# A change to a kernel

A Trainium2 kernel in Tile. Each change is traced through the code before it is run; then its result is given, and at the end why.

## The inputs

From the reference program:

~~~python
D_MODEL = 1024
BATCH = 1
SEQ = 512
DEPTH = 1
CHUNK = 64
Q_BLOCK = 128
N_MEM = 256
HEAD_DIM = 64
A_HEADS = 4
A_QK_DIM = HEAD_DIM
A_V_DIM = 2 * HEAD_DIM
B_HEADS = 8
B_DIM = HEAD_DIM
B_LEFT_CHUNKS = 8
B_BAND = B_LEFT_CHUNKS + 1
REL_CLIP = 128
C_HEADS = 4
C_DIM = 128
D_FF = 2816
ROPE_THETA = 10000.0
EPS = 1e-6
NEG = -1e30
N_BRANCH = 3
A_Q = A_HEADS * 2 * A_QK_DIM
A_V = A_HEADS * A_V_DIM
B_W = B_HEADS * B_DIM
C_W = C_HEADS * C_DIM
BRANCH_W = 512
IN_COLS = 2 * A_Q + A_V + 3 * B_W + C_W
kernel_name = "hybrid_streaming_diff_chunk_mem_layer"
_first_inputs = setup_inputs
_narrow_inputs = setup_inputs
~~~

The reference program's inputs, by name, type and shape:

~~~text
x: float32 [1, 512, 1024]
mem: float32 [1, 256, 1024]
ffn1_norm: float32 [1, 1024]
ffn1_wg: float32 [1, 1024, 2816]
ffn1_wu: float32 [1, 1024, 2816]
ffn1_wd: float32 [1, 2816, 1024]
mix_norm: float32 [1, 1024]
w_in: float32 [1, 1024, 3584]
a_q_norm: float32 [1, 64]
a_k_norm: float32 [1, 64]
a_lambda: float32 [1, 4, 64]
a_sub_norm: float32 [1, 128]
b_q_norm: float32 [1, 64]
b_k_norm: float32 [1, 64]
b_rel_bias: float32 [1, 8, 257]
mem_norm: float32 [1, 1024]
w_mem_kv: float32 [1, 1024, 1024]
c_q_norm: float32 [1, 128]
c_k_norm: float32 [1, 128]
w_gate: float32 [1, 1024, 3072]
b_gate: float32 [1, 3072]
w_branch: float32 [1, 3, 512, 1024]
w_out: float32 [1, 1024, 1024]
ffn2_norm: float32 [1, 1024]
ffn2_wg: float32 [1, 1024, 2816]
ffn2_wu: float32 [1, 1024, 2816]
ffn2_wd: float32 [1, 2816, 1024]
final_norm: float32 [1, 1024]
~~~

## The kernel

This version passes the check below.

~~~python
import math
from contextlib import ExitStack
import numpy as np
import concourse.bass as bass
import concourse.tile as tile
from concourse import mybir
from concourse.masks import make_identity
from concourse._compat import with_exitstack
F32 = mybir.dt.float32
F32R = mybir.dt.float32r
AF = mybir.ActivationFunctionType
ALU = mybir.AluOpType
AX = mybir.AxisListType
PSUM = bass.MemoryType.PSUM
P = 128
D = 1024
S = 512
NT = S // P
ND = D // P
DFF = 2816
NF = DFF // P
NM = 256
NMT = NM // P
EPS = 1e-6
NEG = -1e30
AHEAD = 600
LAMBDA_INIT = 0.8 - 0.6 * math.exp(-0.3 * 0)
C_SCALE = 128 ** -0.5
@with_exitstack
def layer_kernel(ctx: ExitStack, tc: tile.TileContext, a: dict, out: bass.AP):
    nc = tc.nc
    base = ctx.enter_context(tc.tile_pool(name="base", bufs=1))
    pp = ctx.enter_context(tc.tile_pool(name="pp", bufs=1, space=PSUM, reuse_waits="tile"))
    BANKS = {"s": 2, "g": 2, "p": 1, "o": 1, "t": 2}
    def f32(ap):
        return ap.bitcast(F32)
    def bank(tag):
        return pp.tile([P, 512], F32, tag=tag, name="ps_" + tag, bufs=BANKS[tag])
    turn = [0]
    def pair():
        tags = (("s", "s"), ("g", "g"), ("p", "o"))[turn[0] % 3]
        turn[0] += 1
        return [bank(t) for t in tags]
    def buf4k(name):
        return base.tile([P, 1024], F32, tag="raw", name=name, bufs=5)
    def split(raw, hi, lo):
        nc.scalar.copy(out=hi, in_=raw)
        nc.vector.tensor_tensor(out=lo, in0=raw, in1=f32(hi), op=ALU.subtract)
    norm_pool = [None]
    def scratch(name):
        pool, tag, bufs = norm_pool[0]
        return pool.tile([P, 1024], F32, tag=tag, name=name, bufs=bufs)
    def load(src, n):
        raw = buf4k("wraw")[:, :n]
        dst = raw
        if len(src.shape) == 3:
            dst = raw.rearrange("p (a b) -> p a b", a=src.shape[1])
        nc.sync.dma_start(out=dst, in_=src)
        return raw
    def weight(src, n, pool=None, tags=("whi", "wlo"), bufs=4):
        raw = load(src, n)
        hi, lo = ((pool or base).tile([P, 1024], F32R, tag=t, name=t, bufs=bufs)[:, :n] for t in tags)
        split(raw, hi, lo)
        return hi, lo
    def mm3(ps, st, mv, first, last):
        nc.tensor.matmul(ps, lhsT=st[0], rhs=mv[0], start=first, stop=False)
        nc.tensor.matmul(ps, lhsT=st[0], rhs=mv[1], start=False, stop=False)
        return nc.tensor.matmul(ps, lhsT=st[1], rhs=mv[0], start=False, stop=last)
    def tiny(name, n=8, bufs=4):
        return base.tile([P, 8], F32, tag="y_" + name, name=name, bufs=bufs)[:, :n]
    def rsqrt(ms, who=""):
        n = ms.shape[-1]
        rs = tiny("rs" + who, n)
        nc.gpsimd.tensor_tensor(out=rs, in0=ms, in1=mhalf[:, :n], op=ALU.pow)
        return rs
    def rsqrt_mean(ss, n, inv, who):
        ms = tiny("ms" + who, n)
        nc.vector.tensor_scalar(out=ms, in0=ss, scalar1=inv, scalar2=EPS, op0=ALU.mult, op1=ALU.add)
        return rsqrt(ms, who)
    def load_gain(name):
        g = scratch("gain")
        nc.sync.dma_start(out=g, in_=a[name].partition_broadcast(P))
        return g
    def square_half(src, dump, ss):
        nc.scalar.activation(out=dump, in_=src, func=AF.Square, scale=1.0 / 32.0, accum_out=ss)
    def norm_half(xn, src, rs, gain, dh):
        d = slice(dh * 512, dh * 512 + 512)
        nc.vector.scalar_tensor_tensor(out=xn[:, d], in0=src[:, d], scalar=rs, in1=gain[:, d],
                                       op0=ALU.mult, op1=ALU.mult)
    def transpose_half(xn, hh, hl, t, dh):
        ps = bank("t")
        for k in range(4):
            c = (dh * 4 + k) * P
            nc.tensor.transpose(ps[:, k * P:(k + 1) * P], xn[:, c:c + P], ident)
        cols = slice(t * P, (t + 1) * P)
        split(ps.rearrange("p (k t) -> p k t", k=4), hh[:, dh * 4:dh * 4 + 4, cols], hl[:, dh * 4:dh * 4 + 4, cols])
    def norm_T(src, ss, gain, h, t):
        ms = tiny("ms", 1)
        nc.vector.tensor_scalar(out=ms, in0=ss[:, 0:1], scalar1=EPS, scalar2=ss[:, 1:2], op0=ALU.add, op1=ALU.add)
        rs = rsqrt(ms)
        xn = scratch("xn")
        for dh in range(2):
            norm_half(xn, src, rs, gain, dh)
            transpose_half(xn, h[0], h[1], t, dh)
    def rows_T(src, gain, h, t):
        ss = tiny("ss", 2)
        dump = scratch("sq")
        for dh in range(2):
            d = slice(dh * 512, dh * 512 + 512)
            square_half(src[:, d], dump[:, d], ss[:, dh:dh + 1])
        norm_T(src, ss, gain, h, t)
    def new_hT():
        hh = base.tile([P, ND, S], F32R, tag="hh", name="hh")
        hl = base.tile([P, ND, S], F32R, tag="hl", name="hl")
        return hh, hl
    memp = tc.tile_pool(name="memp", bufs=1, reuse_waits="tile")
    mem_pool = memp.__enter__()
    norm_pool[0] = (mem_pool, "norm", 3)
    x_dram = nc.dram_tensor("x_mid", (S, D), F32, kind="Internal").ap()
    x_sb = base.tile([P, NT, D], F32, tag="xy", name="x_sb")
    x_v = a["x"].rearrange("(t p) d -> p t d", p=P)
    for t in range(NT):
        nc.sync.dma_start(out=x_sb[:, t, :], in_=x_v[:, t, :])
        if t == 0:
            gain1 = load_gain("ffn1_norm")
    ident = base.tile([P, P], F32, name="ident")
    make_identity(nc, ident)
    identr = base.tile([P, P], F32R, name="identr")
    nc.vector.tensor_copy(out=identr, in_=ident)
    mhalf = base.tile([P, 8], F32, name="mhalf")
    nc.vector.memset(mhalf, -0.5)
    def add_product(x_sb, stat, nk, w, scale, after=None, rest_tags=None):
        chunks = [(k, min(2, nk - k)) for k in range(0, nk, 2)]
        ntail = 3
        sss = {}
        for dh in range(2):
            d = slice(dh * 512, dh * 512 + 512)
            acc = pair() + pair()
            def chunk(c, *where):
                k0, n = c
                src = w[k0 * P:(k0 + n) * P, d].rearrange("(k p) d -> p k d", p=P)
                return weight(src, n * 512, *where)
            def mms(t, c, wc):
                k0, n = c
                for k in range(n):
                    mm3(acc[t], stat(k0 + k, t), (wc[0][:, k * 512:k * 512 + 512], wc[1][:, k * 512:k * 512 + 512]),
                        k0 + k == 0, k0 + k == nk - 1)
            for c in chunks[:-ntail]:
                wc = chunk(c)
                for t in range(NT):
                    mms(t, c, wc)
            where = [(base, rest_tags, 2)] * 2 + [()] if rest_tags else [()] * ntail
            rest = [(c, chunk(c, *wh)) for c, wh in zip(chunks[-ntail:], where)]
            for t in range(NT):
                for c, wc in rest:
                    mms(t, c, wc)
                nc.vector.scalar_tensor_tensor(out=x_sb[:, t, d], in0=acc[t], scalar=scale, in1=x_sb[:, t, d],
                                               op0=ALU.mult, op1=ALU.add)
                if after:
                    if dh == 0:
                        sss[t] = tiny("sst", 2)
                    square_half(x_sb[:, t, d], acc[t], sss[t][:, dh:dh + 1])
                    if dh == 1:
                        after(t, sss[t])
    def ffn(pre, x_sb, h, after, between=None):
        w1 = a[pre + "_w1"]
        wd = a[pre + "_wd"]
        hh, hl = h
        nf = NF // 2
        with tc.tile_pool(name=pre, bufs=1, reuse_waits="tile") as fp:
            for half in range(2):
                f0 = half * nf
                gt = []
                def up_mm(ps, w, c0, c1):
                    for k in range(ND):
                        o = slice(k * P, (k + 1) * P)
                        mm3(ps[:, c0:c1], (w[0][:, o], w[1][:, o]), (hh[:, k, c0:c1], hl[:, k, c0:c1]),
                            k == 0, k == ND - 1)
                def finish(ps_g, ps_u):
                    sg = fp.tile([P, S], F32, tag="sg", name="sg", bufs=2)
                    nc.scalar.activation(out=sg, in_=ps_g, func=AF.Silu)
                    pr = fp.tile([P, S], F32, tag="pr", name="pr", bufs=2)
                    nc.vector.tensor_tensor(out=pr, in0=sg, in1=ps_u, op=ALU.mult)
                    gh = fp.tile([P, S], F32R, tag="gh", name="gh", bufs=nf)
                    gl = fp.tile([P, S], F32R, tag="gl", name="gl", bufs=nf)
                    split(pr, gh, gl)
                    gt.append((gh, gl))
                ft = 0
                while ft < nf:
                    group = 2 if half == 0 and ft == 0 else 1
                    ws, pss = [], []
                    for i in range(group):
                        ws.append([weight(w1[f0 + ft + i, j], 1024) for j in range(2)])
                        pss.append(pair())
                    for c0, c1 in [(0, 256), (256, 512)] if group == 2 else [(0, 512)]:
                        for i in range(group):
                            for j in range(2):
                                up_mm(pss[i][j], ws[i][j], c0, c1)
                    for i in range(group):
                        finish(*pss[i])
                    ft += group
                def stat(k, t):
                    return tuple(g[:, t * P:(t + 1) * P] for g in gt[k])
                add_product(x_sb, stat, nf, wd[f0 * P:(f0 + nf) * P, :], 0.5, after if half else None)
                if half == 0 and between:
                    between()
    mT = [mem_pool.tile([P, ND, NM], F32R, name=n) for n in ("mh", "ml")]
    def mem_rows():
        gain = load_gain("mem_norm")
        for t in range(NMT):
            mt = scratch("mt")
            nc.sync.dma_start(out=mt, in_=a["mem"][t * P:(t + 1) * P, :])
            rows_T(mt, gain, mT, t)
    h1 = new_hT()
    for t in range(NT):
        rows_T(x_sb[:, t, :], gain1, h1, t)
    mix_in = {}
    def row_mix(t, ss):
        if t == 0:
            mix_in["g"] = load_gain("mix_norm")
            mix_in["h"] = new_hT()
        norm_T(x_sb[:, t, :], ss, mix_in["g"], mix_in["h"], t)
        nc.sync.dma_start(out=x_dram[t * P:(t + 1) * P, :], in_=x_sb[:, t, :])
    ffn("ffn1", x_sb, h1, row_mix, between=mem_rows)
    h2 = mix_in["h"]
    def heads(ap, n):
        return ap.rearrange("p (h d) -> p h d", h=n)
    def rows_product(acc, actT, w, c0, **where):
        for c in range(4):
            wc = weight(w[c * 256:(c + 1) * 256, c0:c0 + 512].rearrange("(k p) n -> p k n", p=P), 1024, **where)
            for t, ps in enumerate(acc):
                for j in range(2):
                    k, o = 2 * c + j, slice(j * 512, j * 512 + 512)
                    mm3(ps, tuple(m[:, k, t * P:(t + 1) * P] for m in actT), (wc[0][:, o], wc[1][:, o]),
                        k == 0, k == ND - 1)
        return acc
    def head_norm(src, dst, sq):
        nh, hd = src.shape[1], src.shape[2]
        nc.scalar.activation(out=sq, in_=src, func=AF.Square)
        ss = tiny("hss", nh)
        nc.vector.tensor_reduce(out=ss, in_=sq, axis=AX.X, op=ALU.add)
        rs = rsqrt_mean(ss, nh, 1.0 / hd, "h")
        nc.vector.tensor_tensor(out=dst, in0=src, in1=rs.unsqueeze(2).broadcast_to([P, nh, hd]), op=ALU.mult)
    def norm4(ps, yn, sq, gain):
        head_norm(heads(ps, 4), heads(yn, 4), heads(sq, 4))
        v = heads(yn, 4)
        nc.vector.tensor_tensor(out=v, in0=v, in1=gain.unsqueeze(1).broadcast_to([P, 4, 128]), op=ALU.mult)
        return yn
    def heads_T(yn, dst, cols):
        ps = bank("t")
        for h in range(4):
            nc.tensor.transpose(ps[:, h * P:(h + 1) * P], yn[:, h * P:(h + 1) * P], ident)
        split(heads(ps, 4), dst[0][:, :, cols], dst[1][:, :, cols])
    mem_w = dict(pool=mem_pool, tags=("mwh", "mwl"), bufs=2)
    gck = mem_pool.tile([P, P], F32, name="gck")
    nc.sync.dma_start(out=gck, in_=a["c_k_norm"].partition_broadcast(P))
    mkT = [base.tile([P, 4, NM], F32R, tag="w4", name=n, bufs=2) for n in ("mkh", "mkl")]
    mk_ps = rows_product([bank("s") for _ in range(NMT)], mT, a["w_mem_kv"], 0, **mem_w)
    for t in range(NMT):
        yn = mem_pool.tile([P, 512], F32, tag="mk", name="mk", bufs=3)
        sq = mem_pool.tile([P, 512], F32, tag="mk", name="mksq", bufs=3)
        heads_T(norm4(mk_ps[t], yn, sq, gck), mkT, slice(t * P, (t + 1) * P))
    cq_ps = rows_product([bank(t) for t in ("p", "o", "g", "g")], h2, a["w_in"], 3072)
    mv_ps = rows_product([bank("s") for _ in range(NMT)], mT, a["w_mem_kv"], 512, **mem_w)
    mv = base.tile([P, NMT, 512], F32, tag="kx", name="mv", bufs=2)
    for t in range(NMT):
        nc.scalar.copy(out=mv[:, t, :], in_=mv_ps[t])
    memp.__exit__(None, None, None)
    norm_pool[0] = (base, "raw", 5)
    y_sb = base.tile([P, ND, S], F32, tag="xy", name="y_sb")
    mix = tc.tile_pool(name="mix", bufs=1, reuse_waits="tile")
    mp = mix.__enter__()
    def bcast(name, src, n):
        g = mp.tile([P, n], F32, name=name)
        nc.sync.dma_start(out=g, in_=src.partition_broadcast(P))
        return g
    gcq = bcast("gcq", a["c_q_norm"], 128)
    gsub = bcast("gsub", a["a_sub_norm"], 128)
    nc.vector.tensor_scalar(out=gsub, in0=gsub, scalar1=1.0 - LAMBDA_INIT, scalar2=None, op0=ALU.mult)
    gb = mp.tile([P, 2, 64], F32, name="gb")
    ga = mp.tile([P, 2, 64], F32, name="ga")
    for g, pre in ((ga, "a"), (gb, "b")):
        nc.sync.dma_start(out=g[:, 0, :], in_=a[pre + "_q_norm"].partition_broadcast(P))
        nc.sync.dma_start(out=g[:, 1, :], in_=a[pre + "_k_norm"].partition_broadcast(P))
        nc.vector.tensor_scalar(out=g[:, 0, :], in0=g[:, 0, :], scalar1=0.125, scalar2=None, op0=ALU.mult)
    cg = mp.tile([P, NT, 2, 64], F32, name="cg")
    sg = mp.tile([P, NT, 2, 64], F32, name="sg")
    rope = a["rope"].rearrange("(t p) c j -> p t c j", p=P)
    for c in range(2):
        nc.sync.dma_start(out=cg[:, :, c, :], in_=rope[:, :, 0, :])
        nc.sync.dma_start(out=sg[:, :, c, :], in_=rope[:, :, 1, :])
        nc.gpsimd.tensor_tensor(out=cg[:, :, c, :], in0=cg[:, :, c, :],
                                in1=ga[:, c, :].unsqueeze(1).broadcast_to([P, NT, 64]), op=ALU.mult)
        for hf in range(2):
            o, i = slice(hf * 32, hf * 32 + 32), slice(32 - hf * 32, 64 - hf * 32)
            nc.gpsimd.tensor_tensor(out=sg[:, :, c, o], in0=sg[:, :, c, o],
                                    in1=ga[:, c, i].unsqueeze(1).broadcast_to([P, NT, 32]), op=ALU.mult)
    la = mp.tile([P, 2, 2, 64], F32, tag="y2", name="la", bufs=2)
    nc.sync.dma_start(out=la, in_=a["a_lambda"].rearrange("(u v) d -> u v d", u=2).partition_broadcast(P))
    lp = mp.tile([P, 2, 64], F32, tag="yb", name="lp", bufs=2)
    nc.vector.tensor_tensor(out=lp, in0=la[:, :, 0, :], in1=la[:, :, 1, :], op=ALU.mult)
    le = mp.tile([P, 4], F32, name="le")
    nc.vector.tensor_reduce(out=le[:, 0:2], in_=lp, axis=AX.X, op=ALU.add)
    nc.scalar.activation(out=le[:, 0:2], in_=le[:, 0:2], func=AF.Exp)
    nlam = le[:, 2:3]
    nc.vector.tensor_scalar(out=nlam, in0=le[:, 1:2], scalar1=-LAMBDA_INIT, scalar2=le[:, 0:1],
                            op0=ALU.add, op1=ALU.subtract)
    hb = mp.tile([P, 24], F32, name="hb")
    with nc.allow_non_contiguous_dma(reason="3072 words, once"):
        nc.sync.dma_start(out=hb, in_=a["b_gate"].rearrange("(n p) -> p n", p=P))
    nc.vector.tensor_scalar(out=hb, in0=hb, scalar1=0.5, scalar2=None, op0=ALU.mult)
    def p_tile(name):
        return mp.tile([P, 512], F32, tag="p", name=name, bufs=4)
    def pT_tile(name):
        return mp.tile([P, 512], F32, tag="pT", name=name, bufs=2)
    def proj_rows(ps, chunks, t, n):
        cols = slice(t * P, (t + 1) * P)
        for k in range(ND):
            w = chunks[k // 2]
            o = slice((k % 2) * n, (k % 2) * n + n)
            mm3(ps[:, :n], (h2[0][:, k, cols], h2[1][:, k, cols]), (w[0][:, o], w[1][:, o]), k == 0, k == ND - 1)
            yield
    def new_oT(name):
        return (mp.tile([P, 4, S], F32R, tag="oh", name=name + "h", bufs=2),
                mp.tile([P, 4, S], F32R, tag="ol", name=name + "l", bufs=2))
    def p_transposed(pt, n):
        ps = bank("t")
        for j in range(n):
            nc.tensor.transpose(ps[:, j * P:(j + 1) * P], pt[:, j * P:(j + 1) * P], ident)
        pT = pT_tile("pT")
        nc.scalar.copy(out=pT[:, :n * P], in_=ps[:, :n * P])
        return pT
    class MemStep:
        cq = new_oT("cq")
        def __init__(self, i):
            self.i = i
            self.qs = slice(i * P, (i + 1) * P)
        def proj(self):
            yn = mp.tile([P, 512], F32, tag="fh" if self.i < 2 else "fl", name="yn", bufs=2)
            sq = mp.tile([P, 512], F32, tag="gt", name="sq", bufs=2)
            self.yn = norm4(cq_ps[self.i], yn, sq, gcq)
        def qt(self):
            heads_T(self.yn, self.cq, self.qs)
        def sc(self):
            qs = self.qs
            self.sum = tiny("sum", 4)
            self.pts = []
            for hp in range(2):
                s_ps = bank("s")
                sv = heads(s_ps, 2)
                for j in range(2):
                    h = 2 * hp + j
                    mm3(sv[:, j, :], tuple(v[:, h, qs] for v in self.cq), (mkT[0][:, h, :], mkT[1][:, h, :]), True, True)
                nm = tiny("nm", 2)
                nc.vector.tensor_reduce(out=nm, in_=sv, axis=AX.X, op=ALU.max, negate=True)
                nc.vector.tensor_scalar(out=nm, in0=nm, scalar1=C_SCALE, scalar2=None, op0=ALU.mult)
                pt = p_tile("p")
                for j in range(2):
                    h = 2 * hp + j
                    nc.scalar.activation(out=heads(pt, 2)[:, j, :], in_=sv[:, j, :], func=AF.Exp, scale=C_SCALE,
                                         bias=nm[:, j:j + 1], accum_out=self.sum[:, h:h + 1])
                self.pts.append(pt)
        def pt(self):
            self.pT = [p_transposed(pt, 4) for pt in self.pts]
        def pv(self):
            self.o = bank("g")
            for hp, pT in enumerate(self.pT):
                for j in range(4):
                    h, m = 2 * hp + j // NMT, j % NMT
                    hs = slice(h * P, (h + 1) * P)
                    nc.tensor.matmul(self.o[:, hs], lhsT=pT[:, j * P:(j + 1) * P], rhs=mv[:, m, hs],
                                     start=m == 0, stop=m == NMT - 1)
            nc.vector.reciprocal(out=self.sum, in_=self.sum)
            self.ot_sb = mp.tile([P, 512], F32, tag="fl", name="ot", bufs=2)
            nc.vector.tensor_tensor(out=heads(self.ot_sb, 4), in0=heads(self.o, 4),
                                    in1=self.sum.unsqueeze(2).broadcast_to([P, 4, P]), op=ALU.mult)
        def ot(self):
            ps = bank("t")
            for h in range(4):
                nc.tensor.transpose(ps[:, h * P:(h + 1) * P], self.ot_sb[:, h * P:(h + 1) * P], ident)
            split(heads(ps, 4), oc[0][:, :, self.qs], oc[1][:, :, self.qs])
    class Unit:
        def __init__(self, u, oT):
            self.u, self.isa, self.oT = u, u < 4, oT
            self.ws = None
        def start(self):
            self.ws = [weight(a["w_u"][self.u, c], 768) for c in range(4)]
            self.qk = mp.tile([P, 4, S], F32R, tag="qk", name="qk", bufs=2)
            self.kx = base.tile([P, 2, S], F32R, tag="kx", name="kx", bufs=2)
            self.v = mp.tile([P, NT, P], F32, tag="vt", name="vt", bufs=2)
            if not self.isa:
                self.wb = base.tile([P, 2, 512], F32, tag="w4", name="wb", bufs=2)
                for c in range(2):
                    nc.sync.dma_start(out=self.wb[:, c, :], in_=a["relb"][(self.u - 4) * 2 + c])
                nc.gpsimd.memset(self.wb[0:64, :, 448:512], NEG)
    class UnitStep:
        def __init__(self, unit, i):
            self.un, self.i = unit, i
            self.qs = slice(i * P, (i + 1) * P)
        def proj(self):
            un, t = self.un, self.i
            if t == 0:
                un.start()
            ps = bank("p")
            yield from proj_rows(ps, un.ws, t, 384)
            with tc.high_priority(offset=AHEAD):
                x = heads(ps[:, 0:256], 4)
                sq = mp.tile([P, 4, 64], F32, tag="squ", name="squ", bufs=2)
                nc.scalar.activation(out=sq, in_=x, func=AF.Square)
                nc.scalar.copy(out=un.v[:, t, :], in_=ps[:, 256:384])
                ss = tiny("hss", 4)
                nc.vector.tensor_reduce(out=ss, in_=sq, axis=AX.X, op=ALU.add)
                rs = rsqrt_mean(ss, 4, 1.0 / 64, "h")
                y2 = mp.tile([P, 4, 64], F32, tag="y2", name="y2", bufs=2)
                xq, y2q = (v.rearrange("p (g c) d -> p g c d", g=2) for v in (x, y2))
                def rep(tab):
                    return tab.unsqueeze(2).broadcast_to([P, 2, 2, tab.shape[-1]])
                if un.isa:
                    yb = mp.tile([P, 4, 64], F32, tag="yb", name="yb", bufs=2)
                    ybq = yb.rearrange("p (g c) d -> p g c d", g=2)
                    for hf in range(2):
                        o, i = slice(hf * 32, hf * 32 + 32), slice(32 - hf * 32, 64 - hf * 32)
                        nc.vector.tensor_tensor(out=ybq[:, :, :, o], in0=xq[:, :, :, i], in1=rep(sg[:, t, :, o]),
                                                op=ALU.mult)
                    nc.vector.tensor_tensor(out=y2q, in0=xq, in1=rep(cg[:, t, :, :]), op=ALU.mult)
                    nc.vector.tensor_tensor(out=y2, in0=y2, in1=yb, op=ALU.add)
                else:
                    nc.vector.tensor_tensor(out=y2q, in0=xq, in1=rep(gb), op=ALU.mult)
                nc.vector.tensor_tensor(out=y2, in0=y2, in1=rs.unsqueeze(2).broadcast_to([P, 4, 64]), op=ALU.mult)
                hl = mp.tile([P, 4, 3, 64], F32R, tag="hl3", name="hl3", bufs=2)
                nc.scalar.copy(out=hl[:, :, 0, :], in_=y2)
                nc.vector.tensor_tensor(out=hl[:, :, 1, :], in0=y2, in1=f32(hl[:, :, 0, :]), op=ALU.subtract)
                nc.scalar.copy(out=hl[:, 2:4, 2, :], in_=y2[:, 2:4, :])
            self.hl = hl
        def qt(self):
            un, hl, qs = self.un, self.hl, self.qs
            p1 = bank("t")
            for c in range(4):
                nc.tensor.transpose(p1[:, c * P:(c + 1) * P].bitcast(F32R),
                                    hl[:, c, 0:2, :].rearrange("p a b -> p (a b)"), identr)
            nc.scalar.copy(out=un.qk[:, :, qs], in_=heads(p1, 4))
            p2 = bank("t")
            for c in range(2):
                nc.tensor.transpose(p2[:, c * P:(c + 1) * P].bitcast(F32R),
                                    hl[:, 2 + c, 1:3, :].rearrange("p a b -> p (a b)"), identr)
            nc.vector.tensor_copy(out=un.kx[:, :, qs], in_=heads(p2[:, 0:256], 2))
        def sc(self):
            un, i, qs = self.un, self.i, self.qs
            nk = (i + 1) * P
            self.pts = []
            self.sum = tiny("sum", 2)
            for c in range(2):
                s_ps = bank("s")
                q = un.qk[:, c, qs]
                for j, k in enumerate((un.qk[:, 2 + c, :nk], un.kx[:, c, :nk])):
                    out_ = s_ps[:, :nk]
                    if i == 0:
                        k, out_ = k.unsqueeze(1).broadcast_to([P, 2, P]), heads(s_ps[:, :256], 2)
                    nc.tensor.matmul(out_, lhsT=q, rhs=k, start=j == 0, stop=j == 1)
                pt = p_tile("p")[:, :nk]
                self.pts.append(pt)
                nm = tiny("nm", 1)
                src = s_ps[:, :nk]
                if un.isa:
                    nc.vector.memset(s_ps[0:64, nk - 64:nk], NEG)
                else:
                    nc.vector.tensor_tensor(out=pt, in0=src, in1=un.wb[:, c, 512 - nk:512], op=ALU.add)
                    src = pt
                nc.vector.tensor_reduce(out=nm, in_=src, axis=AX.X, op=ALU.max, negate=True)
                nc.scalar.activation(out=pt, in_=src, func=AF.Exp, bias=nm, accum_out=self.sum[:, c:c + 1])
            self.rr = tiny("rr", 2)
            nc.vector.reciprocal(out=self.rr, in_=self.sum)
            if un.isa:
                cf = tiny("cf", 1)
                nc.vector.tensor_scalar(out=cf, in0=self.rr[:, 1:2], scalar1=self.sum[:, 0:1], scalar2=nlam,
                                        op0=ALU.mult, op1=ALU.mult)
                p0, p1 = self.pts
                nc.vector.scalar_tensor_tensor(out=p0, in0=p1, scalar=cf, in1=p0, op0=ALU.mult, op1=ALU.add)
                self.pts = [p0]
        def pt(self):
            self.pT = [p_transposed(pt, self.i + 1) for pt in self.pts]
        def pv(self):
            un, i = self.un, self.i
            self.o = o = bank("o")
            for c, pT in enumerate(self.pT):
                vs = slice(0, 128) if un.isa else slice(c * 64, c * 64 + 64)
                for j in range(i + 1):
                    nc.tensor.matmul(o[:, vs], lhsT=pT[:, j * P:(j + 1) * P], rhs=un.v[:, j, vs],
                                     start=j == 0, stop=j == i)
            self.ot_sb = ot = mp.tile([P, P], F32, tag="ot", name="ot", bufs=3)
            o, rr = o[:, 0:P], self.rr
            if un.isa:
                ss = tiny("oss", 1)
                nc.scalar.activation(out=ot, in_=o, func=AF.Square, scale=rr[:, 0:1], accum_out=ss)
                rs = rsqrt_mean(ss, 1, 1.0 / P, "o")
                nc.vector.tensor_tensor(out=rs, in0=rs, in1=rr[:, 0:1], op=ALU.mult)
                nc.vector.scalar_tensor_tensor(out=ot, in0=o, scalar=rs, in1=gsub, op0=ALU.mult, op1=ALU.mult)
            else:
                nc.vector.tensor_tensor(out=heads(ot, 2), in0=heads(o, 2),
                                        in1=rr.unsqueeze(2).broadcast_to([P, 2, 64]), op=ALU.mult)
        def ot(self):
            un = self.un
            ps = self.o[:, P:2 * P]
            nc.tensor.transpose(ps, self.ot_sb, ident)
            split(ps, *(v[:, un.u % 4, self.qs] for v in un.oT))
    def gate_pieces(n, oT, done=None):
        for d in range(ND):
            g_ps = bank("g")
            for piece in range(2):
                raw = load(a["w_gb"][n, d, piece], 768)
                hi = mp.tile([P, 768], F32R, tag="fh", name="fh", bufs=2)
                lo = mp.tile([P, 768], F32R, tag="fl", name="fl", bufs=2)
                split(raw, hi, lo)
                for j in range(6):
                    k = piece * 6 + j
                    w = (hi[:, j * P:(j + 1) * P], lo[:, j * P:(j + 1) * P])
                    if k < ND:
                        mm3(g_ps, w, (h2[0][:, k, :], h2[1][:, k, :]), k == 0, k == ND - 1)
                        if k == ND - 1:
                            gt = mp.tile([P, S], F32, tag="gt", name="gt", bufs=2)
                            nc.scalar.activation(out=gt, in_=g_ps, func=AF.Tanh, scale=0.5,
                                                 bias=hb[:, n * ND + d:n * ND + d + 1])
                            b_ps = bank("g")
                    else:
                        k -= ND
                        mm3(b_ps, w, tuple(v[:, k, :] for v in oT), k == 0, k == 3)
                    if j < 5:
                        yield
                if piece:
                    y = y_sb[:, d, :]
                    if n == 2:
                        nc.vector.scalar_tensor_tensor(out=y, in0=gt, scalar=1.0, in1=b_ps, op0=ALU.add, op1=ALU.mult)
                    else:
                        nc.vector.scalar_tensor_tensor(out=gt, in0=gt, scalar=1.0, in1=b_ps, op0=ALU.add, op1=ALU.mult)
                        nc.gpsimd.tensor_tensor(out=y, in0=y, in1=gt, op=ALU.add)
                    if done:
                        done(d)
                yield
    def advance(gen, n):
        for _ in range(n):
            next(gen, None)
    oc = new_oT("oc")
    nxt = {"qt": "sc", "sc": "pt", "pt": "pv", "pv": "ot"}
    todo = {(kind, stage): [] for kind in "cu" for stage in ("qt", "sc", "pt", "pv", "ot")}
    def due(kind, stage, most=NT):
        steps = todo[kind, stage][:most]
        del todo[kind, stage][:most]
        for st in steps:
            with tc.high_priority(offset=AHEAD):
                getattr(st, stage)()
            if stage in nxt:
                todo[kind, nxt[stage]].append(st)
    def born(kind, step):
        todo[kind, "qt"].append(step)
    def run_both(step):
        pr = step.proj()
        advance(pr, 2)
        due("c", "ot")
        advance(pr, 1)
        due("c", "pt")
        due("c", "sc", most=1)
        advance(pr, 1)
        due("u", "ot")
        due("u", "pt")
        advance(pr, 2)
        due("u", "qt")
        due("c", "qt")
        advance(pr, 3)
        due("c", "pv")
        due("u", "pv")
        due("u", "sc")
        born("u", step)
    def run(step, fill, n):
        pr = step.proj() if step else fill
        advance(pr, 2)
        due("u", "ot")
        due("c", "ot")
        advance(pr, 2)
        due("u", "pt")
        due("c", "pt")
        advance(pr, 2 if step else 1)
        due("u", "qt")
        advance(pr, 3 if step else 0)
        due("c", "pv")
        advance(fill, 1)
        due("u", "sc")
        advance(fill, 1)
        due("u", "pv")
        advance(fill, n - 2)
        if step:
            born("u", step)
    yT = []
    def y_done(d):
        if d == 0:
            yT.append(new_oT("y"))
        if d == 4:
            yT.append([mp.tile([P, 4, S], F32R, tag="qk", name=n, bufs=2) for n in ("yh", "yl")])
        yh, yl = (v[:, d % 4, :] for v in yT[d // 4])
        nc.scalar.mul(out=yh, in_=y_sb[:, d, :], mul=0.5)
        nc.vector.scalar_tensor_tensor(out=yl, in0=y_sb[:, d, :], scalar=0.5, in1=f32(yh),
                                       op0=ALU.mult, op1=ALU.subtract)
    def fillers():
        yield from gate_pieces(2, oc)
        yield from gate_pieces(0, oa)
        yield from gate_pieces(1, ob, y_done)
    with tc.manual_schedule(engines={mybir.EngineType.PE}):
        for i in range(NT):
            step = MemStep(i)
            step.proj()
            born("c", step)
        due("c", "qt", most=2)
        oa = new_oT("oa")
        fill = fillers()
        for u in range(8):
            if u == 4:
                ob = new_oT("ob")
            un = Unit(u, oa if u < 4 else ob)
            for i in range(NT):
                if u == 0:
                    run_both(UnitStep(un, i))
                else:
                    run(UnitStep(un, i), fill, 7 if u < 4 else 6)
        for _ in range(3):
            run(None, fill, 2)
        for _ in fill:
            pass
    x_sb = base.tile([P, NT, D], F32, tag="xy", name="x_sb")
    for t in range(NT):
        nc.sync.dma_start(out=x_sb[:, t, :], in_=x_dram[t * P:(t + 1) * P, :])
    ffn_in = {}
    def row_ffn(t, ss):
        if t == 0:
            ffn_in["g"] = load_gain("ffn2_norm")
            ffn_in["h"] = new_hT()
        norm_T(x_sb[:, t, :], ss, ffn_in["g"], ffn_in["h"], t)
    add_product(x_sb, lambda k, t: tuple(v[:, k % 4, t * P:(t + 1) * P] for v in yT[k // 4]), ND, a["w_out"], 1.0,
                row_ffn, rest_tags=("kx", "w4"))
    mix.__exit__(None, None, None)
    gf = []
    def row_out(t, ss):
        if t == 0:
            gf.append(load_gain("final_norm"))
        ms = tiny("ms", 1)
        nc.vector.tensor_scalar(out=ms, in0=ss[:, 0:1], scalar1=EPS, scalar2=ss[:, 1:2], op0=ALU.add, op1=ALU.add)
        rs = rsqrt(ms)
        xn = scratch("xn")
        for dh in range(2):
            d = slice(dh * 512, dh * 512 + 512)
            norm_half(xn, x_sb[:, t, :], rs, gf[0], dh)
            nc.sync.dma_start(out=out[t * P:(t + 1) * P, d], in_=xn[:, d])
    ffn("ffn2", x_sb, ffn_in["h"], row_out)
def _rope_table():
    half = 32
    inv = np.float32(10000.0) ** (-np.arange(half, dtype=np.float32) / np.float32(half))
    ang = np.arange(S, dtype=np.float32)[:, None] * inv.astype(np.float32)[None, :]
    c, s = np.cos(ang).astype(np.float32), np.sin(ang).astype(np.float32)
    return np.ascontiguousarray(np.stack([np.concatenate([c, c], 1), np.concatenate([-s, s], 1)], 1))
def _layout(inputs):
    f = {k: np.asarray(v) for k, v in inputs.items()}
    c = np.ascontiguousarray
    r = {"x": c(f["x"][0]), "mem": c(f["mem"][0]), "rope": _rope_table()}
    for k in ("ffn1_norm", "mix_norm", "a_q_norm", "a_k_norm", "a_lambda", "a_sub_norm", "b_q_norm", "b_k_norm",
              "mem_norm", "w_mem_kv", "c_q_norm", "c_k_norm", "b_gate", "w_out", "ffn2_norm", "final_norm", "w_in",
              "ffn1_wd", "ffn2_wd"):
        r[k] = c(f[k][0])
    for pre in ("ffn1", "ffn2"):
        w = np.stack([f[pre + "_wg"][0], f[pre + "_wu"][0]])
        w = w.reshape(2, ND, P, NF, P).transpose(3, 0, 2, 1, 4)
        r[pre + "_w1"] = c(w).reshape(NF, 2, P, ND * P)
    w = f["w_in"][0][:, :3072].reshape(4, 2, P, 2, 3, 4, P)
    w = w.transpose(3, 5, 0, 2, 1, 4, 6)
    r["w_u"] = c(w).reshape(8, 4, P, 768)
    w = f["w_gate"][0].reshape(ND, P, 3, ND, P).transpose(2, 3, 1, 0, 4)
    b = f["w_branch"][0].reshape(3, 4, P, ND, P).transpose(0, 3, 2, 1, 4)
    w = np.concatenate([w, b], axis=3).reshape(3, ND, P, 2, 768)
    r["w_gb"] = c(w.transpose(0, 1, 3, 2, 4))
    idx = np.minimum(np.arange(P)[:, None] - np.arange(512)[None, :] + 384, 128) + 128
    r["relb"] = c(f["b_rel_bias"][0][:, idx])
    return r
def kernel(**inputs):
    import concourse.bacc as bacc
    from concourse.bass_utils import run_bass_kernel_spmd
    nc = bacc.Bacc("TRN2", target_bir_lowering=False, num_devices=1, dynamic_dma_scratch_size=1024)
    arrays, aps = {}, {}
    for name, v in _layout(inputs).items():
        arrays[f"in_{name}"] = v
        aps[name] = nc.dram_tensor(f"in_{name}", v.shape, mybir.dt.from_np(v.dtype), kind="ExternalInput").ap()
    out = nc.dram_tensor("out", (S, D), F32, kind="ExternalOutput").ap()
    with tile.TileContext(nc, schedule_with_timeline_sim=True) as tc:
        layer_kernel(tc, aps, out)
    r = run_bass_kernel_spmd(nc, [arrays], core_ids=[0])
    return r.results[0]["out"].reshape(1, S, D)
~~~

## The check

Each version is built for the chip and then run in the instruction-level simulator with its race detector on. The run must end, and the outputs must be finite and agree with the reference within bounds. A version can fail by a data race, a semaphore race, a deadlock, NaN or inf, wrong values, a read of memory that it has not written, or a refusal by the build. The simulator fills memory that was never written with NaN and refuses most reads of bytes that still belong to an earlier tile. Tile gives a tile its slot at its first write; tiles of one tag take their slots in the order in which the code first writes them, while other ready work may be reordered; a deadlock over slots is found when the kernel is built.

## Change 1, to the kernel above

~~~diff
--- before.py
+++ after.py
@@ -260,11 +260,11 @@
         yn = mem_pool.tile([P, 512], F32, tag="mk", name="mk", bufs=3)
         sq = mem_pool.tile([P, 512], F32, tag="mk", name="mksq", bufs=3)
         heads_T(norm4(mk_ps[t], yn, sq, gck), mkT, slice(t * P, (t + 1) * P))
-    cq_ps = rows_product([bank(t) for t in ("p", "o", "g", "g")], h2, a["w_in"], 3072)
     mv_ps = rows_product([bank("s") for _ in range(NMT)], mT, a["w_mem_kv"], 512, **mem_w)
     mv = base.tile([P, NMT, 512], F32, tag="kx", name="mv", bufs=2)
     for t in range(NMT):
         nc.scalar.copy(out=mv[:, t, :], in_=mv_ps[t])
+    cq_ps = rows_product([bank(t) for t in ("o", "g", "g", "s")], h2, a["w_in"], 3072)
     memp.__exit__(None, None, None)
     norm_pool[0] = (base, "raw", 5)
     y_sb = base.tile([P, ND, S], F32, tag="xy", name="y_sb")
@@ -346,7 +346,7 @@
             self.sum = tiny("sum", 4)
             self.pts = []
             for hp in range(2):
-                s_ps = bank("s")
+                s_ps = bank("g")
                 sv = heads(s_ps, 2)
                 for j in range(2):
                     h = 2 * hp + j
@@ -363,7 +363,7 @@
         def pt(self):
             self.pT = [p_transposed(pt, 4) for pt in self.pts]
         def pv(self):
-            self.o = bank("g")
+            self.o = bank("s")
             for hp, pT in enumerate(self.pT):
                 for j in range(4):
                     h, m = 2 * hp + j // NMT, j % NMT
@@ -554,38 +554,38 @@
         todo[kind, "qt"].append(step)
     def run_both(step):
         pr = step.proj()
-        advance(pr, 2)
-        due("c", "ot")
-        advance(pr, 1)
-        due("c", "pt")
         due("c", "sc", most=1)
-        advance(pr, 1)
-        due("u", "ot")
-        due("u", "pt")
-        advance(pr, 2)
-        due("u", "qt")
-        due("c", "qt")
-        advance(pr, 3)
-        due("c", "pv")
-        due("u", "pv")
-        due("u", "sc")
-        born("u", step)
-    def run(step, fill, n):
-        pr = step.proj() if step else fill
         advance(pr, 2)
         due("u", "ot")
         due("c", "ot")
         advance(pr, 2)
         due("u", "pt")
+        advance(pr, 2)
+        due("u", "qt")
+        advance(pr, 3)
+        due("c", "qt", most=2)
         due("c", "pt")
+        due("u", "pv")
+        due("u", "sc")
+        due("c", "pv")
+        born("u", step)
+    def run(step, fill, n):
+        pr = step.proj() if step else fill
+        due("c", "sc")
+        advance(pr, 2)
+        due("u", "ot")
+        due("c", "ot")
+        advance(pr, 2)
+        due("u", "pt")
         advance(pr, 2 if step else 1)
         due("u", "qt")
         advance(pr, 3 if step else 0)
-        due("c", "pv")
+        due("c", "pt")
         advance(fill, 1)
         due("u", "sc")
         advance(fill, 1)
         due("u", "pv")
+        due("c", "pv")
         advance(fill, n - 2)
         if step:
             born("u", step)
@@ -608,7 +608,6 @@
             step = MemStep(i)
             step.proj()
             born("c", step)
-        due("c", "qt", most=2)
         oa = new_oT("oa")
         fill = fillers()
         for u in range(8):
~~~

### Trace

1. Hunks in order.
 - Hunk 1 moves `cq_ps` after the `mv` copies and takes banks o, g, g, s in place of p, o, g, g.
 - Hunk 2 puts MemStep scores in tag `g`.
 - Hunk 3 puts MemStep `self.o` in tag `s`.
 - Hunk 4 rewrites the stage order of `run_both` and `run`. `due("c","sc",most=1)` goes first, `due("c","qt",most=2)` goes late, `u pv`/`u sc` precede `c pv`, and `run` gains `due("c","sc")`.
 - Hunk 5 drops the `due("c", "qt", most=2)` before the unit loop.
 - Tags touched include PSUM s, g, o, p; SBUF `fh`, `fl`, `p`, `pT`, `oh`, `ol`, `kx`.

2. Hunk 1. Can `cq_ps` get its banks? Tag `s` has two buffers. `mv_ps` holds both until `nc.scalar.copy(out=mv[:, t, :], in_=mv_ps[t])`, and those copies depend on nothing later. One `s` bank, the single `o` and two `g` then serve. All four are read by `norm4(cq_ps[self.i], ...)` in the loop before the units, so they free up. `h2` stays live and does not lie in `mem_pool`. Closed.

3. Hunk 5, `yn` tiles. M0 and M1 hold the two `fh` slots, M2 and M3 the two `fl` slots, until `heads_T`. Unit stages use neither, and fillers start at u=1. The first other `fl` writer is M0's `ot_sb`. Closed once the stages are laid out below.

4. Stages by hand, M = MemStep, U = step of unit 0.
 - (0,0): c sc empty; c qt M0, M1; U0 born.
 - (0,1): c sc M0; u qt U0; c qt M2, M3; c pt M0; u sc U0; c pv M0; U1 born.
 - (0,2): c sc M1; c ot M0; u pt U0; u qt U1; c pt M1; u pv U0; u sc U1; c pv M1.
 - (0,3): c sc M2; u ot U0; c ot M1; u pt U1; u qt U2; c pt M2; u pv U1; u sc U2; c pv M2.
 - (1,0): c sc M3; u ot U1; c ot M2; and so on, c pv M3 last.

 M0's `ot_sb` comes after M2 and M3 have been transposed, which settles step 3.

5. Tag `pT`, two buffers. In (0,2) U0 takes one and M1 two. Does the third starve? Its copy waits for U0's tile, freed by u pv U0. That is the next PE work after M1's transposes and needs only U0's tile, `un.v` and bank `o`. It clears. Tag `p`: M1's two plus U0's two make at most four of four; U0's `p1` goes in u sc and its `p0` at u pt, before U1 takes two.

6. Tag `kx`: `mv` and unit 0's `kx` fill two slots. Unit 1's `kx` is first written at its u qt in (1,1), after c pv M3 in (1,0), the last read of `mv`. No starvation there.

7. Tags `oh`/`ol`, `bufs=2`, are shared by `cq`, `oc`, `oa`, `ob` and the first `yT` pair. First writes in order:
 - `cq` by `heads_T(self.yn, self.cq, self.qs)` in (0,0).
 - `oc` by c ot M0 in (0,2).
 - `oa` by u ot U0 in (0,3), `split(ps, *(v[:, un.u % 4, self.qs] for v in un.oT))`.

 `oc` is read by fillers from u=1, so `oa` can only take the slots of `cq`. When is `cq` last read? By `mm3(sv[:, j, :], tuple(v[:, h, qs] for v in self.cq), ...)` of M3, now in (1,0). `oa`'s first write, issued in (0,3), therefore waits for a matmul one round later.

8. Is that only a delay? `ps = self.o[:, P:2 * P]` lies in U0's `o` bank, and `BANKS` gives `"o": 1`. The waiting split keeps that bank. Later in (0,3), u pv U1 does `self.o = o = bank("o")` and its first matmul needs the bank. The code runs under `tc.manual_schedule(engines={mybir.EngineType.PE})`, so PE keeps the written order; the Trainium skill's PSUM page also says matmuls start and complete in program order. U1's matmul thus stands ahead of M3's score matmuls.

 The ring is: U1 pv waits for bank `o`; the bank waits for U0's split; the split waits for `cq`'s slot; the slot waits for M3 sc; M3 sc stands behind U1 pv on PE.

9. Did the old order close this? There M0 and M1 were transposed before the loop, so c sc took M0 in (0,0) and M3 in (0,3), at a point before `due("u", "ot")`. `cq` was read out just before `oa` was first written. Dropping the early qt delays each sc by a round and removes that.

10. Remaining places. In (1,0) the `g` banks of M3 sc free before the filler's `g_ps`. `oc` is complete at c ot M3 in (1,1), ahead of the ninth filler advance, which reads k=8. The new `s` use in c pv follows u sc and frees by its multiply. These hold.

11. Forecast: the ring of step 8 rests on slot counts and PE order, not on timing, so it is met on every schedule. It should show as a deadlock over slots while the kernel is built.

Verdict before the run: it deadlocks (chance of passing: 4 in 100).

### Result

The version deadlocked.

~~~text
DeadlockException: Deadlock detected!
Tile wb_5359 (needed by I-5360, InstDMACopy from kernel.py::394) is waiting for a slot of tag 'w4' of pool 'base' (bufs=2); all of that tag's slots are held by mkh_2690, mkl_2691.
Tile oah_3094 (needed by I-3513, InstTensorCopy from kernel.py::47) is waiting for a slot of tag 'oh' of pool 'mix' (bufs=2); all of that tag's slots are held by cqh_3044, och_3046.
Tile ps_o_3589 (needed by I-3590, InstMatmult from kernel.py::488) is waiting for a slot of tag 'o' of pool 'pp' (bufs=1); all of that tag's slots are held by ps_o_3433.
Tile pT_3587 (needed by I-3588, InstTensorCopy from kernel.py::331) is waiting for a slot of tag 'pT' (without tag= or offset=, a tile's tag is its name) of pool 'mix' (bufs=2); all of that tag's slots are held by pT_3531, pT_3580.
Tile fh_3985 (needed by I-3987, InstTensorCopy from kernel.py::47) is waiting for a slot of tag 'fh' (without tag= or offset=, a tile's tag is its name) of pool 'mix' (bufs=2); all of that tag's slots are held by fh_3777, fh_3848.
Tile wraw_4246 (needed by I-4247, InstDMACopy from kernel.py::58) is waiting for a slot of tag 'raw' of pool 'base' (bufs=5); all of that tag's slots are held by wraw_3775, wraw_3846, wraw_3983, wraw_4102, wraw_4228.
If the tiles on a line above must be live at the same time, raise bufs= for their tag or give some of them another tag.
  line 688, in kernel: with tile.TileContext(nc, schedule_with_timeline_sim=True) as tc:
~~~

## Trying a fix

Steps 8 and 9 found this: oah_3094 lacks cqh_3044's slot, so ps_o_3433 stays held and the matmul for ps_o_3589 blocks PE before M3's scores. The trigger is the deleted early `due("c", "qt", most=2)`; restoring it reads `cq` out first, without more SBUF.

~~~diff
--- before.py
+++ after.py
@@ -609,4 +609,5 @@
             step.proj()
             born("c", step)
+        due("c", "qt", most=2)
         oa = new_oT("oa")
         fill = fillers()
~~~

M0 to M3 now score at the head of (0,0) to (0,3), so `cq` is read out before U0's `ot` needs its slot. M2 and M3 are transposed in (0,0) before M0's `ot_sb` takes `fl`. Tag `p` needs at most four of four; in (0,2) and (0,3) the third `pT` waits only for the unit's next `pv`. The remaining risk is a miscounted slot around the new `g` and `s` banks. Chance of passing: 90 in 100.

The patched version passed the check.

The run confirms that the restored `due("c", "qt", most=2)` cures the fault for the check. It ran only in the simulator, not on a chip. The patched version passes with the other four hunks kept. What it gives up is all of hunk 5: M0 and M1 are transposed before the unit loop again, not inside `run_both`. The forecast's counts for `p` and `pT` match the code, but no run isolates them.

## Why change 1 failed

The deciding rule is that a tile's first write waits for the last use of the tile whose slot it takes, so that use must not stand on PE behind work which the waiting write blocks. It comes from the code's slot counts and written PE order; the message confirms the slot waits but does not print the PE order. Before the change, M3's scores stood ahead of the fourth `due("u", "ot")`.

On a chip. The build stops while the instructions are being ordered, so no program exists and nothing reaches a chip.

The trace in hindsight. Step 8 decided it, on step 7's list of `oh` first writes and step 4's stage table; both recount correctly against the code. Step 9's account of the old order also holds, and the patched version bears it out. Step 8 took PE's fixed order from the `manual_schedule` line, whose definition is not printed; the result agrees. Step 5 cleared the three `pT` requests at i=2; the message's `pT` line is the i=3 case, stuck only because U1's `pv` is. The build stopped in (0,3), before step 10's places in (1,0) and (1,1); only its new `s` use in c pv comes earlier, for M0 in (0,1) and M1 in (0,2).

To carry over. When a hand-ordered PE schedule delays stages, list the first write of each tile sharing a tag and check that the last PE read of the tile it replaces comes before any PE work that the waiting write blocks, here through a one-buffer PSUM bank it still holds.
